# A change to a kernel

A Trainium2 kernel in Tile for eight cores. Each change is traced through the code before it is run; then its result is given, and at the end why.

## The inputs

From the reference program:

~~~python
D_MODEL = 2048
BATCH = 1
SEQ = 512
DEPTH = 1
CHUNK = 64
Q_BLOCK = 128
EPS = 1e-6
A_HEADS = 8
A_HEAD_DIM = 64
A_V_DIM = 2 * A_HEAD_DIM
A_WIDTH = A_HEADS * A_V_DIM
QK_COLS = A_HEADS * 2 * A_HEAD_DIM
G_GROUPS = 8
G_CHUNK = 128
G_GROUP_DIM = 128
G_WIDTH = G_GROUPS * G_GROUP_DIM
N_BRANCHES = 2
IN_COLS = 2 * QK_COLS + A_WIDTH + 2 * G_WIDTH + N_BRANCHES * D_MODEL
SPLITS = [QK_COLS, 2 * QK_COLS, 2 * QK_COLS + A_WIDTH, 2 * QK_COLS + A_WIDTH + 2 * G_WIDTH]
P_HEADS = 8
P_NKEYS = 128
P_NEXPERTS = P_NKEYS * P_NKEYS
P_KEY_DIM = 256
P_HALF = P_KEY_DIM // 2
P_TOPK = 16
P_TOKEN_BLOCK = 128
kernel_name = "hybrid_diffattn_gmlp_peer_block"
_first_inputs = setup_float32
_narrow_inputs = setup_float32
~~~

The reference program's inputs, by name, type and shape, before any split over the cores:

~~~text
x: bfloat16 [1, 512, 2048]
attn_norm: bfloat16 [1, 2048]
w_in: bfloat16 [1, 2048, 9216]
diff_lambda: bfloat16 [1, 4, 64]
diff_subln: bfloat16 [1, 128]
gmlp_norm: bfloat16 [1, 1024]
gmlp_ws: bfloat16 [1, 8, 128, 128]
gmlp_bs: bfloat16 [1, 8, 128]
w_branch_a: bfloat16 [1, 1024, 2048]
w_branch_b: bfloat16 [1, 1024, 2048]
w_out: bfloat16 [1, 2048, 2048]
ffn_norm: bfloat16 [1, 2048]
peer_wq: bfloat16 [1, 2048, 2048]
peer_subkeys: bfloat16 [1, 2, 128, 128]
peer_u: bfloat16 [1, 16384, 2048]
peer_v: bfloat16 [1, 16384, 2048]
final_norm: bfloat16 [2048]
~~~

## The kernel

This version passes the check below.

~~~python
from contextlib import ExitStack
import concourse.bass as bass
from concourse import mybir
from concourse.masks import make_identity
C8 = ("core_a", "core_b", "hbm")
ALU = mybir.AluOpType
AF = mybir.ActivationFunctionType
AX = mybir.AxisListType
BF = mybir.dt.bfloat16
F32 = mybir.dt.float32
U32 = mybir.dt.uint32
GROUPS = [list(range(8))]
EPS = 1e-6
def input_shard_spec():
    return {
        "gmlp_norm": (None, C8),
        "gmlp_ws": (None, C8, None, None),
        "gmlp_bs": (None, C8, None),
        "w_branch_a": (None, None, C8),
        "w_branch_b": (None, None, C8),
        "w_out": (None, None, C8),
        "ffn_norm": (None, C8),
        "peer_wq": (None, None, C8),
        "peer_u": (None, C8, None),
        "peer_v": (None, C8, None),
    }
def kernel(tc, ins, outs):
    nc = tc.nc
    V, S, T, G, SY = nc.vector, nc.scalar, nc.tensor, nc.gpsimd, nc.sync
    es = ExitStack()
    es.enter_context(tc.manual_schedule())
    def pool(name, bufs=1, **kw):
        return es.enter_context(tc.tile_pool(name=name, bufs=bufs, **kw))
    def xchg(out_ap, in_ap, stream=None, **pat):
        with tc.collective(replica_groups=GROUPS, shared_outs=[out_ap], sems=1, stream=stream) as cc:
            (recv,) = cc.sems
            n = cc.remote_dma_broadcast_einops(out_ap, in_ap, remote_sem=recv, **pat)
            cc.wait_inc(recv, n, acquire=[out_ap])
    def block(outs_, stream):
        cm = tc.collective(replica_groups=GROUPS, shared_outs=list(outs_), sems=len(outs_), stream=stream)
        cc = cm.__enter__()
        sems = list(cc.sems)
        def send(out_ap, in_ap, **pat):
            recv = sems.pop(0)
            n = cc.remote_dma_broadcast_einops(out_ap, in_ap, remote_sem=recv, **pat)
            cc.wait_inc(recv, n, acquire=[out_ap])
            if not sems:
                cm.__exit__(None, None, None)
        return send
    cp = pool("const")
    uvp = pool("uv", bufs=1)
    free = list(range(18))
    def slot():
        i = free.pop(0)
        return uvp.tile([128, 16, 128], BF, name=f"uv{i}", tag=f"uv{i}"), i
    hp = pool("hp")
    psp = pool("ps", bufs=8, space=bass.MemoryType.PSUM)
    def bank(dt=F32, shape=(128, 512)):
        return psp.tile(list(shape), dt, name="bank", tag="bank")
    attp_cm = tc.tile_pool(name="att", bufs=1)
    attp = attp_cm.__enter__()
    mid_cm = tc.tile_pool(name="mid", bufs=1)
    mid = mid_cm.__enter__()
    hv = [slice(f * 256, (f + 1) * 256) for f in range(2)]
    x = ins["x"]
    w_in = ins["w_in"]
    k512 = lambda t: t[:].rearrange("p a b -> p (a b)").rearrange("p (k c) -> p k c", c=512)
    k256 = lambda t: t[:].rearrange("p a b -> p (a b)").rearrange("p (k c) -> p k c", c=256)
    early_s = {}
    NT = 4
    def eslot(n):
        t, i = slot()
        early_s.setdefault(n, []).append(i)
        return t
    xT = [k512(eslot("x")) for _ in range(4)]
    xk = lambda k: xT[k // 4][:, k % 4, :]
    wg = [[k256(eslot(f"g{br}")) for _ in range(2)] for br in range(2)]
    wgk = lambda br, k, c0: wg[br][k // 8][:, k % 8, c0:c0 + 128]
    wk, wqq, wzv, wav, wu = [eslot(n) for n in ("k", "q", "zv", "av", "u")]
    (wba_, wba_s), (wbb_, wbb_s), (wo0_, wo0_s), (wo1_, wo1_s) = [slot() for _ in range(4)]
    wba, wbb, wo = k256(wba_), k256(wbb_), [k256(wo0_), k256(wo1_)]
    def xload(i):
        SY.dma_start_transpose(out=xT[i], in_=x[0, :, i * 512:(i + 1) * 512])
    gst = cp.tile([16, 128], BF, name="gst")
    xload(0)
    S.preload_act_table_set("natural_log_exp_and_others")
    pid_s = S.partition_id()
    S.dma_start(out=gst[:], in_=ins["attn_norm"][0, :].rearrange("(k p) -> k p", p=128))
    for i in range(4):
        S.dma_start(out=wg[0][i // 2][:, (i % 2) * 4:(i % 2) * 4 + 4, :],
                    in_=w_in[0, i * 512:(i + 1) * 512, bass.ds(pid_s * 256 + 5120, 256)].rearrange("(k p) c -> p k c", p=128))
    xload(1)
    pid = SY.partition_id()
    for i in range(2, 4):
        xload(i)
    pid_v = V.partition_id()
    def wload(dst, col, n=128, e=SY, k0=0, k1=16):
        e.dma_start(out=dst, in_=w_in[0, k0 * 128:k1 * 128, bass.ds((pid_s if e is S else pid) * n + col, n)]
                    .rearrange("(k p) c -> p k c", p=128))
    wload(wzv[:], 4096)
    wload(wu[:], 3072)
    xres = hp.tile([128, 2, 512], BF, name="xres", tag="xr")
    SY.dma_start_transpose(out=xres[:], in_=x[0, :, bass.ds(pid * 256, 256)])
    wsT = cp.tile([128, 128], BF, name="wsT")
    SY.dma_start_transpose(out=wsT[:].unsqueeze(1), in_=ins["gmlp_ws"][0, 0, :, :])
    skT = cp.tile([128, 2, 128], BF, name="skT")
    SY.dma_start_transpose(
        out=skT[:].rearrange("j p n -> j (p n)").unsqueeze(1),
        in_=ins["peer_subkeys"][0].rearrange("p n j -> (p n) j"),
    )
    wload(wqq[:], 0)
    lp = cp.tile([128, 256], BF, name="lp")
    SY.dma_start(out=lp[:], in_=ins["diff_lambda"][:].rearrange("o a b -> o (a b)").to_broadcast((128, 256)))
    gst2 = cp.tile([3, 128], BF, name="gst2")
    SY.dma_start(out=gst2[0:2, :], in_=ins["ffn_norm"][0, :].rearrange("(k p) -> k p", p=128))
    SY.dma_start(out=gst2[2:3, :], in_=ins["diff_subln"][0:1, :])
    gnb = cp.tile([128, 128], BF, name="gnb")
    SY.dma_start(out=gnb[:], in_=ins["gmlp_norm"][0:1, :].to_broadcast((128, 128)))
    bsr = cp.tile([128, 128], BF, name="bsr")
    V.memset(bsr[:], 0.0)
    SY.dma_start(out=bsr[0:1, :], in_=ins["gmlp_bs"][0, :, :])
    wload(wav[:], 2048)
    for i in range(2):
        wload(wg[1][i], 5120 + 2048, 256, SY, i * 8, i * 8 + 8)
    wpq = hp.tile([128, 16, 256], BF, name="wpq")
    uT, us = {}, {}
    def u_load(e):
        uT[e], us[e] = slot()
        SY.dma_start_transpose(out=uT[e][:], in_=ins["peer_u"][0, e * 128:(e + 1) * 128, :])
    def gate(dst, src):
        V.tensor_copy(out=dst, in_=src)
    ident = cp.tile([128, 128], BF, name="ident")
    make_identity(nc, ident[:])
    identf = cp.tile([128, 128], F32, name="identf")
    V.tensor_copy(out=identf[:], in_=ident[:])
    ones = cp.tile([128, 128], BF, name="ones")
    V.memset(ones[:], 1.0)
    onesf = cp.tile([128, 128], F32, name="onesf")
    V.memset(onesf[:], 1.0)
    mean = cp.tile([128, 1], F32, name="mean")
    V.memset(mean[:], 1.0 / 128)
    epst = cp.tile([128, 1], F32, name="epst")
    V.memset(epst[:], EPS)
    mhalf = cp.tile([128, 4], F32, name="mhalf")
    V.memset(mhalf[:], -0.5)
    pw = bank()
    for i in range(7):
        T.matmul(pw[:], lhsT=ones[:], rhs=ones[:].unsqueeze(1).to_broadcast((128, 4, 128)), start=True, stop=True)
    pg = bank(BF, (128, 1024))
    T.transpose(pg[:, 0:16], gst[:], ident[0:16, 0:16])
    gT = cp.tile([128, 16], F32, name="gT")
    V.tensor_copy(out=gT[:], in_=pg[:, 0:16])
    iob = cp.tile([128, 128], BF, name="iob")
    G.iota(iob[:], pattern=[[1, 128]], base=0, channel_multiplier=0, allow_small_or_imprecise_dtypes=True)
    io16 = cp.tile([128, 16], F32, name="io16")
    G.iota(io16[:], pattern=[[1, 16]], base=0, channel_multiplier=0, allow_small_or_imprecise_dtypes=True)
    sl8 = cp.tile([128, 8], F32, name="sl8")
    for h in range(8):
        V.memset(sl8[:, h:h + 1], 2.0 ** -(h + 1))
    slope = cp.tile([128, 1], F32, name="slope")
    V.tensor_copy(out=slope[:], in_=sl8[:, bass.ds(pid_v, 1)])
    tmpp_cm = tc.tile_pool(name="tmpp", bufs=1)
    tmpp = tmpp_cm.__enter__()
    rab = tmpp.tile([128, 2, 2, 256], F32, name="rab", tag="zg")
    ra, rb_ = rab[:, 0, :, :], rab[:, 1, :, :]
    pc = attp.tile([128, 1], F32, name="pc")
    G.iota(ra, pattern=[[256, 2], [0, 256]], base=0, channel_multiplier=0, allow_small_or_imprecise_dtypes=True)
    G.iota(rb_, pattern=[[0, 2], [1, 256]], base=0, channel_multiplier=0, allow_small_or_imprecise_dtypes=True)
    for i in range(2):
        G.iota(pc[i * 64:(i + 1) * 64, :], pattern=[[0, 1]], base=0, channel_multiplier=1, allow_small_or_imprecise_dtypes=True)
    km = [attp.tile([128, 512], BF, name=f"km{m}") for m in range(2)]
    qm = [attp.tile([128, 512], BF, name=f"qm{m}") for m in range(2)]
    oth = [slice(64, 128), slice(0, 64)]
    own_ = [slice(0, 64), slice(64, 128)]
    bia = [slice(64, 66), slice(0, 2)]
    def bias_rows():
        V.tensor_sub(out=rb_, in0=rb_, in1=ra)
        V.scalar_tensor_tensor(out=ra, in0=rb_, scalar=pc[:, 0:1], in1=ra, op0=ALU.mult, op1=ALU.add)
        for m in range(2):
            V.memset(km[m][oth[m], :], 0.0)
            V.memset(qm[m][oth[m], :], 1.0)
            V.tensor_scalar(out=km[m][bia[m], :], in0=ra[bia[m]].rearrange("p a b -> p (a b)"),
                            scalar1=slope[bia[m], 0:1], scalar2=None, op0=ALU.mult)
    dd = attp.tile([128, 128], F32, name="dd")
    G.iota(dd[:], pattern=[[1, 128]], base=0, channel_multiplier=-1, allow_small_or_imprecise_dtypes=True)
    corr = cp.tile([128, 128], BF, name="corr")
    def diag_rows():
        V.tensor_scalar(out=dd[:], in0=dd[:], scalar1=0.0, scalar2=-2.0, op0=ALU.max, op1=ALU.mult)
        V.tensor_scalar(out=corr[:], in0=dd[:], scalar1=slope[:, 0:1], scalar2=None, op0=ALU.mult)
        V.memset(corr[0:64, 64:128], -1e30)
    eb = cp.tile([16, 128], F32, name="eb")
    V.memset(eb[:], 1.0)
    G.affine_select(out=eb[:], in_=eb[:], pattern=[[1, 128]], compare_op=ALU.is_ge, fill=0.0, base=0, channel_multiplier=-8)
    G.affine_select(out=eb[:], in_=eb[:], pattern=[[-1, 128]], compare_op=ALU.is_ge, fill=0.0, base=7, channel_multiplier=8)
    sqp_cm = tc.tile_pool(name="sqp", bufs=8)
    sqp = sqp_cm.__enter__()
    def proj_part(ps, w, ks, cols=slice(0, 512)):
        for k in ks:
            T.matmul(ps[:, 0:cols.stop - cols.start], lhsT=w(k), rhs=xk(k)[:, cols], start=(k == 0), stop=(k == 15))
    def proj(w):
        ps = bank()
        proj_part(ps, lambda k: w[:, k, :], range(16))
        return ps
    zu = tmpp.tile([128, 512], BF, name="zu")
    ssx = bank()
    psg = [bank() for _ in range(2)]
    pair = lambda a, b: V.tensor_tensor(out=a[:], in0=a[:], in1=b[:], op=ALU.add)
    sqs = []
    def ssx_mm(k):
        T.matmul(ssx[:], lhsT=ones[:], rhs=sqs[k][:], start=(k == 0), stop=(k == 12))
    for k in range(16):
        sq = sqp.tile([128, 512], BF, name="sq")
        sqs.append(sq)
        if k % 4 == 0:
            V.tensor_tensor(out=sq[:], in0=xk(k), in1=xk(k), op=ALU.mult)
        else:
            S.activation(out=sq[:], in_=xk(k), func=AF.Square)
        V.tensor_scalar(out=xk(k), in0=xk(k), scalar1=gT[:, k:k + 1], scalar2=None, op0=ALU.mult)
        for c in range(2):
            proj_part(psg[c], lambda k: wgk(0, k, c * 128), [k])
        if k % 4 == 1 and k > 4:
            pair(sqs[k - 3], sqs[k - 2])
        if k % 4 == 2:
            if k > 4:
                pair(sqs[k - 6], sqs[k - 4])
            pair(sqs[k - 2], sqs[k - 1])
        if k % 4 == 3 and k > 4:
            ssx_mm(k - 7)
        if k == 7:
            S.copy(out=wk[0:1, 0, 0:1], in_=sqs[6][0:1, 0:1])
            wload(wk[:], 1024, 128, S)
    pair(sqs[14], sqs[15])
    pair(sqs[12], sqs[14])
    psk = bank()
    proj_part(psk, lambda k: wk[:, k, :], range(2))
    ssx_mm(12)
    proj_part(psk, lambda k: wk[:, k, :], range(2, 16))
    pb_ = bank()
    T.matmul(pb_[:, 0:128], lhsT=eb[:], rhs=eb[:], start=True, stop=True)
    bones = cp.tile([128, 128], F32, name="bones")
    V.tensor_copy(out=bones[:], in_=pb_[:, 0:128])
    bias_rows()
    diag_rows()
    r_bc = attp.tile([128, 512], F32, name="r_bc")
    S.activation(out=r_bc[:], in_=ssx[:], func=AF.Ln, scale=1.0 / 2048, bias=epst[:, 0:1])
    S.activation(out=r_bc[:], in_=r_bc[:], func=AF.Exp, scale=-0.5)
    S.preload_act_table_set("gelu_and_others")
    zg = tmpp.tile([128, 2, 512], BF, name="zg", tag="zg")
    th = attp.tile([128, 2, 2, 512], F32, name="th")
    for c in range(2):
        V.tensor_tensor(out=zg[:, c, :], in0=psg[c][:], in1=r_bc[:], op=ALU.mult)
    for m in range(2):
        V.tensor_tensor(out=km[m][own_[m], :], in0=psk[own_[m], :], in1=r_bc[own_[m], :], op=ALU.mult)
    rn_ps = bank()
    for tb in range(4):
        T.matmul(rn_ps[:, tb:tb + 1], lhsT=r_bc[:, tb * 128:(tb + 1) * 128], rhs=mean[:], start=True, stop=True)
    r_n = attp.tile([128, 4], F32, name="r_n")
    V.tensor_copy(out=r_n[:], in_=rn_ps[:, 0:4])
    for c in range(2):
        S.activation(out=th[:, 0, c, :], in_=zg[:, c, :], func=AF.Tanh, scale=0.5)
    def tok_mm(ps, w, tbs):
        for tb in tbs:
            for k in range(16):
                T.matmul(ps[:, tb * 128:(tb + 1) * 128], lhsT=xk(k)[:, tb * 128:(tb + 1) * 128], rhs=w[:, k, :],
                         start=(k == 0), stop=(k == 15))
    zvp = bank()
    tok_mm(zvp, wzv, range(4))
    u_sb = attp.tile([128, 512], BF, name="u_sb")
    gv = attp.tile([128, 4, 128], F32, name="gv")
    ssv = attp.tile([128, 4], F32, name="ssv")
    junk = attp.tile([128, 128], F32, name="junk")
    for tb in range(4):
        S.activation(out=gv[:, tb, :], in_=zvp[:, tb * 128:(tb + 1) * 128], func=AF.Gelu, scale=r_n[:, tb:tb + 1])
        V.scalar_tensor_tensor(out=junk[:], in0=gv[:, tb, :], scalar=1.0, in1=gv[:, tb, :], op0=ALU.mult, op1=ALU.mult,
                               accum_out=ssv[:, tb:tb + 1])
    ssv_all = attp.tile([128, 8, 4], F32, name="ssv_all")
    G.affine_select(out=wsT[:], in_=wsT[:], pattern=[[1, 128]], compare_op=ALU.is_ge, fill=0.0, base=0,
                    channel_multiplier=-1)
    gate(wbb[0:1, 0, 0:1], ssv[0:1, 0:1])
    SY.dma_start(out=wbb, in_=ins["w_branch_b"][0].rearrange("(k p) c -> p k c", p=128))
    SY.dma_start(out=wba, in_=ins["w_branch_a"][0].rearrange("(k p) c -> p k c", p=128))
    xchg(ssv_all[:], ssv[:], stream="s0", repeat="R p f -> S p R f")
    psu = proj(wu)
    free.extend(early_s["g0"] + early_s["k"] + early_s["zv"] + early_s["u"])
    for e in range(NT):
        u_load(e)
    V.tensor_tensor(out=zu[:], in0=psu[:], in1=r_bc[:], op=ALU.mult)
    S.activation(out=u_sb[:], in_=zu[:], func=AF.Gelu)
    S.preload_act_table_set("natural_log_exp_and_others")
    lt = attp.tile([128, 64], F32, name="lt")
    ld = attp.tile([128, 2], F32, name="ld")
    for i in range(2):
        V.scalar_tensor_tensor(out=lt[:], in0=lp[:, i * 128:i * 128 + 64], scalar=1.0, in1=lp[:, i * 128 + 64:i * 128 + 128],
                               op0=ALU.mult, op1=ALU.mult, accum_out=ld[:, i:i + 1])
    S.activation(out=ld[:], in_=ld[:], func=AF.Exp)
    nlam = cp.tile([128, 1], F32, name="nlam")
    V.scalar_tensor_tensor(out=nlam[:], in0=ld[:, 1:2], scalar=-0.2, in1=ld[:, 0:1], op0=ALU.add, op1=ALU.subtract)
    rv = attp.tile([128, 4], F32, name="rv")
    V.tensor_reduce(out=rv[:], in_=ssv_all[:].rearrange("p r f -> p f r"), axis=AX.X, op=ALU.add)
    V.tensor_scalar(out=rv[:], in0=rv[:], scalar1=1.0 / 1024, scalar2=EPS, op0=ALU.mult, op1=ALU.add)
    G.tensor_tensor(out=rv[:], in0=rv[:], in1=mhalf[:], op=ALU.pow)
    psq = bank()
    proj_part(psq, lambda k: wqq[:, k, :], range(16))
    for m in range(2):
        V.scalar_tensor_tensor(out=qm[m][own_[m], :], in0=psq[own_[m], :], scalar=0.125, in1=r_bc[own_[m], :],
                               op0=ALU.mult, op1=ALU.mult)
    pg2 = bank(BF, (128, 1024))
    T.transpose(pg2[:, 0:3], gst2[:], ident[0:3, 0:3])
    gT2 = cp.tile([128, 3], F32, name="gT2")
    V.tensor_copy(out=gT2[:], in_=pg2[:, 0:3])
    gsub = cp.tile([128, 1], F32, name="gsub")
    V.tensor_scalar(out=gsub[:], in0=gT2[:, 2:3], scalar1=0.8, scalar2=None, op0=ALU.mult)
    vz = attp.tile([128, 4, 128], BF, name="vz")
    def av_mm(i):
        avp = bank()
        tok_mm(avp, wav, (2 * i, 2 * i + 1))
        return avp
    def av_ev(i, avp):
        for tb in (2 * i, 2 * i + 1):
            V.tensor_scalar(out=vz[:, tb, :], in0=avp[:, tb * 128:(tb + 1) * 128], scalar1=r_n[:, tb:tb + 1], scalar2=None, op0=ALU.mult)
    pmp_cm = tc.tile_pool(name="pmp", bufs=2)
    pmp = pmp_cm.__enter__()
    mxs, Zs, pms, dgs, aTs = {}, {}, {}, {}, {}
    def att_s(qb):
        kv = (qb + 1) * 128
        mx = attp.tile([128, 2], F32, name=f"mx{qb}")
        Z = attp.tile([128, 2], F32, name=f"Z{qb}")
        pm = pmp.tile([128, 2, 512], BF, name="pm")
        sp = []
        for m in range(2):
            s_ps = bank()
            T.matmul(s_ps[:, 0:kv], lhsT=qm[m][:, qb * 128:kv], rhs=km[m][:, 0:kv], start=True, stop=False)
            T.matmul(s_ps[:, qb * 128:kv], lhsT=ident[:], rhs=corr[:], start=False, stop=True)
            sp.append(s_ps)
        for m in range(2):
            V.tensor_reduce(out=mx[:, m:m + 1], in_=sp[m][:, 0:kv], axis=AX.X, op=ALU.max)
            V.tensor_scalar(out=mx[:, m:m + 1], in0=mx[:, m:m + 1], scalar1=-1.0, scalar2=None, op0=ALU.mult)
            S.activation(out=pm[:, m, 0:kv], in_=sp[m][:, 0:kv], func=AF.Exp, bias=mx[:, m:m + 1], accum_out=Z[:, m:m + 1])
        Zs[qb], pms[qb] = Z, pm
    def att_d(qb):
        Z = Zs[qb]
        V.reciprocal(out=Z[:], in_=Z[:])
        V.tensor_tensor(out=Z[:, 1:2], in0=Z[:, 1:2], in1=nlam[:], op=ALU.mult)
        dg = pmp.tile([128, 2, 128], BF, name="dg")
        for m in range(2):
            V.tensor_scalar(out=dg[:, m, :], in0=ident[:], scalar1=Z[:, m:m + 1], scalar2=None, op0=ALU.mult)
        dgs[qb] = dg
    def att_a(qb):
        kv = (qb + 1) * 128
        pm, dg = pms[qb], dgs[qb]
        a_ps = bank()
        for kb in range(qb + 1):
            for m in range(2):
                T.matmul(a_ps[:, kb * 128:(kb + 1) * 128], lhsT=pm[:, m, kb * 128:(kb + 1) * 128], rhs=dg[:, m, :],
                         start=(m == 0), stop=(m == 1))
        aT = pmp.tile([128, 512], BF, name="aT")
        S.copy(out=aT[:, 0:kv], in_=a_ps[:, 0:kv])
        aTs[qb] = aT
    oT = [bank() for _ in range(2)]
    def att_o(qb):
        o = (qb % 2) * 128
        for kb in range(qb + 1):
            T.matmul(oT[qb // 2][:, o:o + 128], lhsT=vz[:, kb, :], rhs=aTs[qb][:, kb * 128:(kb + 1) * 128], start=(kb == 0), stop=(kb == qb))
    oab = hp.tile([128, 2, 8, 512], BF, name="oab", tag="hA")
    oa = attp.tile([128, 512], BF, name="oa")
    ob = attp.tile([128, 512], BF, name="ob")
    sqo = attp.tile([128, 512], BF, name="sqo")
    ro = attp.tile([128, 512], F32, name="ro")
    def oa_sq(f):
        S.activation(out=sqo[:, hv[f]], in_=oT[f][:, 0:256], func=AF.Square)
    def oa_half(f):
        sso = bank()
        T.matmul(sso[:, 0:256], lhsT=ones[:], rhs=sqo[:, hv[f]], start=True, stop=True)
        S.activation(out=ro[:, hv[f]], in_=sso[:, 0:256], func=AF.Ln, scale=1.0 / 128, bias=epst[:, 0:1])
        S.activation(out=ro[:, hv[f]], in_=ro[:, hv[f]], func=AF.Exp, scale=-0.5)
        V.scalar_tensor_tensor(out=oa[:, hv[f]], in0=oT[f][:, 0:256], scalar=gsub[:, 0:1], in1=ro[:, hv[f]], op0=ALU.mult, op1=ALU.mult)
        sendo(oab[:, 0, :, hv[f]], oa[:, hv[f]], repeat="R p f -> S p R f")
    avp = av_mm(0)
    att_s(0)
    av_ev(0, avp)
    avp = av_mm(1)
    att_d(0)
    att_s(1)
    vn = attp.tile([128, 4, 128], BF, name="vn")
    for tb in range(4):
        V.scalar_tensor_tensor(out=vn[:, tb, :], in0=gv[:, tb, :], scalar=rv[:, tb:tb + 1], in1=gnb[:], op0=ALU.mult, op1=ALU.mult)
    sendo = block([oab[:, 1, :, :], oab[:, 0, :, hv[0]], oab[:, 0, :, hv[1]]], "s1")
    av_ev(1, avp)
    att_a(0)
    att_d(1)
    att_s(2)
    g2 = bank()
    proj_part(g2, lambda k: wgk(1, k, 0), range(0, 8))
    att_o(0)
    att_a(1)
    sv = bank()
    T.matmul(sv[:], lhsT=ones[:], rhs=bsr[:].unsqueeze(1).to_broadcast((128, 4, 128)), start=True, stop=False)
    for tb in range(4):
        T.matmul(sv[:, tb * 128:(tb + 1) * 128], lhsT=vn[:, tb, :], rhs=wsT[:], start=False, stop=(tb == 3))
    V.tensor_tensor(out=ob[:], in0=sv[:], in1=u_sb[:], op=ALU.mult)
    sendo(oab[:, 1, :, :], ob[:], repeat="R p f -> S p R f")
    gate(wo[0][0:1, 0, 0:1], ob[0:1, 0:1])
    for i in range(2):
        SY.dma_start(out=wo[i], in_=ins["w_out"][0, i * 1024:(i + 1) * 1024, :].rearrange("(k p) c -> p k c", p=128))
    att_d(2)
    att_s(3)
    proj_part(g2, lambda k: wgk(1, k, 0), range(8, 16))
    att_o(1)
    oa_sq(0)
    att_a(2)
    att_d(3)
    zg2 = tmpp.tile([128, 2, 512], BF, name="zg2", tag="zg2")
    V.tensor_tensor(out=zg2[:, 0, :], in0=g2[:], in1=r_bc[:], op=ALU.mult)
    g3 = bank()
    proj_part(g3, lambda k: wgk(1, k, 128), range(4), hv[0])
    oa_half(0)
    gate(wpq[0:1, 0, 0:1], oa[0:1, 0:1])
    SY.dma_start(out=wpq[:], in_=ins["peer_wq"][0].rearrange("(k p) c -> p k c", p=128))
    proj_part(g3, lambda k: wgk(1, k, 128), range(4, 9), hv[0])
    att_o(2)
    att_a(3)
    proj_part(g3, lambda k: wgk(1, k, 128), range(9, 16), hv[0])
    V.tensor_tensor(out=zg2[:, 1, hv[0]], in0=g3[:, 0:256], in1=r_bc[:, hv[0]], op=ALU.mult)
    att_o(3)
    oa_sq(1)
    mT = [mid.tile([128, 2, 256], BF, name=f"mT{f}") for f in range(2)]
    mA = mid.tile([128, 8, 2, 512], BF, name="mA")
    xrg = mid.tile([128, 2, 512], F32, name="xrg")
    ghalf = mid.tile([128, 2], F32, name="ghalf")
    V.tensor_scalar(out=ghalf[:], in0=gT2[:, 0:2], scalar1=0.5, scalar2=None, op0=ALU.mult)
    two = lambda p: p[:].rearrange("p (c f) -> p c f", c=2)
    def branch_mm(br, f):
        ps = []
        for cb in range(2):
            pa = bank()
            for h in range(8):
                T.matmul(pa[:, 0:256], lhsT=(wba, wbb)[br][:, h, cb * 128:(cb + 1) * 128], rhs=oab[:, br, h, hv[f]],
                         start=(h == 0), stop=(h == 7))
            ps.append(pa)
        return ps
    def branch_ev(br, f, cb, pa):
        V.scalar_tensor_tensor(out=th[:, br, cb, hv[f]], in0=th[:, br, cb, hv[f]], scalar=1.0, in1=pa[:, 0:256],
                               op0=ALU.add, op1=ALU.mult)
    def merge(f, cb):
        V.tensor_tensor(out=mT[f][:, cb, :], in0=th[:, 0, cb, hv[f]], in1=th[:, 1, cb, hv[f]], op=ALU.add)
    pbs = branch_mm(1, 0)
    oa_half(1)
    S.preload_act_table_set("gelu_and_others")
    S.activation(out=th[:, 1, 0, :], in_=zg2[:, 0, :], func=AF.Tanh, scale=0.5)
    S.activation(out=th[:, 1, 1, hv[0]], in_=zg2[:, 1, hv[0]], func=AF.Tanh, scale=0.5)
    pas = branch_mm(0, 0)
    for cb in range(2):
        branch_ev(0, 0, cb, pas[cb])
    sendm = block([mA[:, :, :, hv[f]] for f in range(2)], "s0")
    for cb in range(2):
        branch_ev(1, 0, cb, pbs[cb])
        merge(0, cb)
    sendm(mA[:, :, :, hv[0]], mT[0][:], repeat="R p c f -> S p R c f")
    g3 = bank()
    proj_part(g3, lambda k: wgk(1, k, 128), range(16), hv[1])
    V.tensor_tensor(out=zg2[:, 1, hv[1]], in0=g3[:, 0:256], in1=r_bc[:, hv[1]], op=ALU.mult)
    S.activation(out=th[:, 1, 1, hv[1]], in_=zg2[:, 1, hv[1]], func=AF.Tanh, scale=0.5)
    for cb in range(2):
        S.activation(out=xrg[:, cb, :], in_=xres[:, cb, :], func=AF.Copy, scale=gT2[:, cb:cb + 1])
    pbs = branch_mm(1, 1)
    for cb in range(2):
        branch_ev(1, 1, cb, pbs[cb])
    pas = branch_mm(0, 1)
    for cb in range(2):
        branch_ev(0, 1, cb, pas[cb])
        merge(1, cb)
    sendm(mA[:, :, :, hv[1]], mT[1][:], repeat="R p c f -> S p R c f")
    free.extend(early_s["x"] + early_s["g1"] + early_s["q"] + early_s["av"] + [wba_s, wbb_s])
    x2f = th[:, 0, :, :]
    hs = [mid.tile([128, 2, 256], BF, name=f"hs{f}") for f in range(2)]
    sq2 = mid.tile([128, 2, 512], BF, name="sq2")
    x2b = mid.tile([128, 2, 512], BF, name="x2b")
    hAll = hp.tile([128, 8, 2, 512], BF, name="hAll", tag="hA")
    ss2A = hp.tile([128, 8, 4], F32, name="ss2A")
    sendh = None
    for f in range(2):
        if sendh is None:
            sendh = block([hAll[:, :, :, hv[0]], hAll[:, :, :, hv[1]], ss2A[:]], "s1")
        pos = []
        for cb in range(2):
            po = bank()
            for k in range(16):
                T.matmul(po[:, 0:256], lhsT=wo[k // 8][:, k % 8, cb * 128:(cb + 1) * 128],
                         rhs=mA[:, k // 2, k % 2, hv[f]], start=(k == 0), stop=(k == 15))
            V.scalar_tensor_tensor(out=hs[f][:, cb, :], in0=po[:, 0:256], scalar=ghalf[:, cb:cb + 1],
                                   in1=xrg[:, cb, hv[f]], op0=ALU.mult, op1=ALU.add)
            pos.append(po)
        sendh(hAll[:, :, :, hv[f]], hs[f][:], repeat="R p c f -> S p R c f")
        for cb in range(2):
            V.scalar_tensor_tensor(out=x2f[:, cb, hv[f]], in0=pos[cb][:, 0:256], scalar=0.5, in1=xres[:, cb, hv[f]],
                                   op0=ALU.mult, op1=ALU.add)
        S.activation(out=sq2[:, :, hv[f]], in_=x2f[:, :, hv[f]], func=AF.Square)
        S.copy(out=x2b[:, :, hv[f]], in_=x2f[:, :, hv[f]])
    free.extend([wo0_s, wo1_s])
    hch = lambda k: hAll[:, k // 2, k % 2, :]
    qps = [None, None]
    def q_mm(f, p):
        if p == 0:
            qps[f] = bank()
        for k in range(16):
            T.matmul(qps[f][:, p * 256:(p + 1) * 256], lhsT=wpq[:, k, p * 128:(p + 1) * 128], rhs=hch(k)[:, hv[f]],
                     start=(k == 0), stop=(k == 15))
    q_mm(0, 0)
    ss2p = bank()
    for tb in range(4):
        for cb in range(2):
            T.matmul(ss2p[:, tb:tb + 1], lhsT=sq2[:, cb, tb * 128:(tb + 1) * 128], rhs=ones[:, 0:1], start=(cb == 0), stop=(cb == 1))
    ss2 = mid.tile([128, 4], F32, name="ss2")
    V.tensor_copy(out=ss2[:], in_=ss2p[:, 0:4])
    sendh(ss2A[:], ss2[:], repeat="R p f -> S p R f")
    for e in range(NT, 16):
        u_load(e)
    x2n = hp.tile([128, 4, 256], BF, name="x2n", tag="xr")
    xp = bank(BF, (128, 4, 256))
    for tb in range(4):
        for cb in range(2):
            T.transpose(xp[:, tb, cb * 128:(cb + 1) * 128], x2b[:, cb, tb * 128:(tb + 1) * 128], ident[:])
    q_mm(0, 1)
    qp = hp.tile([128, 2, 512], BF, name="qp", tag="qx")
    S.copy(out=qp[:, :, hv[0]], in_=two(qps[0]))
    S.copy(out=x2n[:], in_=xp[:])
    r2n = hp.tile([128, 4], F32, name="r2n")
    V.tensor_reduce(out=r2n[:], in_=ss2A[:].rearrange("p r f -> p f r"), axis=AX.X, op=ALU.add)
    V.tensor_scalar(out=r2n[:], in0=r2n[:], scalar1=1.0 / 2048, scalar2=EPS, op0=ALU.mult, op1=ALU.add)
    G.tensor_tensor(out=r2n[:], in0=r2n[:], in1=mhalf[:], op=ALU.pow)
    q_mm(1, 0)
    sps = {}
    def score_mm(f):
        for tb in (2 * f, 2 * f + 1):
            sps[tb] = bank()
            for p in range(2):
                T.matmul(sps[tb][:, p * 128:(p + 1) * 128], lhsT=qp[:, p, tb * 128:(tb + 1) * 128], rhs=skT[:, p, :],
                         start=True, stop=True)
    score_mm(0)
    q_mm(1, 1)
    S.copy(out=qp[:, :, hv[1]], in_=two(qps[1]))
    r2bc = hp.tile([128, 512], F32, name="r2bc")
    rbp = bank()
    for tb in range(4):
        dgf = mid.tile([128, 128], F32, name=f"dgf{tb}")
        V.tensor_scalar(out=dgf[:], in0=identf[:], scalar1=r2n[:, tb:tb + 1], scalar2=None, op0=ALU.mult)
        T.matmul(rbp[:, tb * 128:(tb + 1) * 128], lhsT=onesf[:], rhs=dgf[:], start=True, stop=True)
    S.copy(out=r2bc[:], in_=rbp[:])
    pmp_cm.__exit__(None, None, None)
    sqp_cm.__exit__(None, None, None)
    tmpp_cm.__exit__(None, None, None)
    mid_cm.__exit__(None, None, None)
    attp_cm.__exit__(None, None, None)
    late_cm = tc.tile_pool(name="late", bufs=1, reuse_waits="tile")
    late = late_cm.__enter__()
    lw_cm = tc.tile_pool(name="lw", bufs=2, reuse_waits="tile")
    lw = lw_cm.__enter__()
    scs = []
    def score_ev(f):
        for tb in (2 * f, 2 * f + 1):
            sc = late.tile([128, 2, 128], F32, name=f"sc{tb}")
            S.copy(out=sc[:].rearrange("t p n -> t (p n)"), in_=sps[tb][:, 0:256])
            scs.append(sc)
    score_ev(0)
    ag = late.tile([128, 16, 512], BF, name="ag")
    wrec = [late.tile([16, 3, 8, 16], BF, name=f"wr{tb}") for tb in range(4)]
    grec = [late.tile([128, 8, 16, 16], BF, name=f"gr{tb}") for tb in range(4)]
    def u_mm(e):
        ps = bank()
        for k in range(16):
            T.matmul(ps[:], lhsT=uT[e][:, k, :], rhs=hch(k), start=(k == 0), stop=(k == 15))
        return ps
    def u_ev(e, ps):
        V.tensor_tensor(out=ag[:, e, :], in0=ps[:], in1=r2bc[:], op=ALU.mult)
    def u_gelu(e):
        S.activation(out=ag[:, e, :], in_=ag[:, e, :], func=AF.Gelu)
    def route(tb):
        sc = scs[tb]
        v16 = lw.tile([128, 2, 16], F32, name="v16")
        i16 = lw.tile([128, 2, 16], U32, name="i16")
        s2 = lw.tile([128, 2, 128], F32, name="s2")
        for p in range(2):
            V.max(out=v16[:, p, 0:8], in_=sc[:, p, :])
            yield
            V.max_index(out=i16[:, p, 0:8], in_max=v16[:, p, 0:8], in_values=sc[:, p, :])
            yield
            V.match_replace(out=s2[:, p, :], in_to_replace=v16[:, p, 0:8], in_values=sc[:, p, :], imm_value=-3.0e38)
            yield
            V.max(out=v16[:, p, 8:16], in_=s2[:, p, :])
            yield
            V.max_index(out=i16[:, p, 8:16], in_max=v16[:, p, 8:16], in_values=s2[:, p, :])
            yield
        i16b = lw.tile([128, 2, 16], BF, name="i16b")
        V.tensor_copy(out=i16b[:], in_=i16[:])
        yield
        cand = lw.tile([128, 16, 16], F32, name="cand")
        V.tensor_tensor(out=cand[:], in0=v16[:, 0, :].unsqueeze(2).to_broadcast((128, 16, 16)),
                        in1=v16[:, 1, :].unsqueeze(1).to_broadcast((128, 16, 16)), op=ALU.add)
        yield
        cf = cand[:].rearrange("t a b -> t (a b)")
        c16 = lw.tile([128, 16], F32, name="c16")
        p16 = lw.tile([128, 16], U32, name="p16")
        cand2 = lw.tile([128, 256], F32, name="cand2")
        V.max(out=c16[:, 0:8], in_=cf)
        yield
        V.max_index(out=p16[:, 0:8], in_max=c16[:, 0:8], in_values=cf)
        yield
        V.match_replace(out=cand2[:], in_to_replace=c16[:, 0:8], in_values=cf, imm_value=-3.0e38)
        yield
        V.max(out=c16[:, 8:16], in_=cand2[:])
        yield
        V.max_index(out=p16[:, 8:16], in_max=c16[:, 8:16], in_values=cand2[:])
        yield
        wsend = lw.tile([128, 48], BF, name="wsend")
        nm = lw.tile([128, 1], F32, name="nm")
        Zr = lw.tile([128, 1], F32, name="Zr")
        ex = lw.tile([128, 16], F32, name="ex")
        V.tensor_scalar(out=nm[:], in0=c16[:, 0:1], scalar1=r2n[:, tb:tb + 1], scalar2=-1.0, op0=ALU.mult, op1=ALU.mult)
        yield
        S.activation(out=ex[:], in_=c16[:], func=AF.Exp, scale=r2n[:, tb:tb + 1], bias=nm[:, 0:1], accum_out=Zr[:])
        V.reciprocal(out=Zr[:], in_=Zr[:])
        yield
        V.tensor_scalar(out=wsend[:, 0:16], in0=ex[:], scalar1=Zr[:, 0:1], scalar2=None, op0=ALU.mult)
        yield
        kk = lw.tile([128, 2, 16], U32, name="kk")
        V.tensor_scalar(out=kk[:, 0, :], in0=p16[:], scalar1=4, scalar2=None, op0=ALU.logical_shift_right)
        yield
        V.tensor_scalar(out=kk[:, 1, :], in0=p16[:], scalar1=15, scalar2=None, op0=ALU.bitwise_and)
        yield
        kf = lw.tile([128, 2, 16], F32, name="kf")
        V.tensor_copy(out=kf[:], in_=kk[:])
        yield
        oh = lw.tile([128, 32, 16], BF, name="oh")
        V.tensor_tensor(out=oh[:], in0=kf[:].rearrange("t p j -> t (p j)").unsqueeze(2).to_broadcast((128, 32, 16)),
                        in1=io16[:].unsqueeze(1).to_broadcast((128, 32, 16)), op=ALU.is_equal)
        yield
        oh4 = oh[:].rearrange("t (p j) k -> t p j k", p=2)
        V.tensor_tensor(out=oh4, in0=oh4, in1=i16b[:].unsqueeze(2).to_broadcast((128, 2, 16, 16)), op=ALU.mult)
        yield
        with nc.allow_low_precision("sums of one index each are exact in bf16"):
            V.tensor_reduce(out=wsend[:, 16:48], in_=oh[:], axis=AX.X, op=ALU.add)
            yield
        xchg(wrec[tb][:], wsend[:].rearrange("t (q j) -> t q j", q=3), rearrange="R (S a) q j -> S a q R j", sizes=dict(S=8), stream="s0")
    own = {}
    def owner_prep(tb):
        pt = bank(BF, (128, 1024))
        for q in range(3):
            T.transpose(pt[:, q * 16:(q + 1) * 16], wrec[tb][:, q, :, :].rearrange("a h j -> a (h j)"), ident[0:16, 0:16])
        wt = lw.tile([128, 3, 16], F32, name="wt")
        V.tensor_copy(out=wt[:].rearrange("p q a -> p (q a)"), in_=pt[:, 0:48])
        wtb = lw.tile([128, 16], BF, name="wtb")
        V.tensor_copy(out=wtb[:], in_=pt[:, 32:48])
        gs = lw.tile([128, 8, 16, 16], BF, name="gs")
        own[tb] = (wt, wtb, gs)
    def owner_build(tb, a8):
        wt, wtb, gs = own[tb]
        R = lw.tile([128, 8, 128], BF, name="R")
        L = lw.tile([128, 8, 128], BF, name="L")
        V.tensor_tensor(out=R[:], in0=iob[:].unsqueeze(1).to_broadcast((128, 8, 128)),
                        in1=wtb[:, a8 * 8:(a8 + 1) * 8].unsqueeze(2).to_broadcast((128, 8, 128)), op=ALU.is_equal)
        for i in range(8):
            a = a8 * 8 + i
            V.tensor_scalar(out=L[:, i, :], in0=iob[:], scalar1=wt[:, 1, a:a + 1], scalar2=wt[:, 0, a:a + 1],
                            op0=ALU.is_equal, op1=ALU.mult)
        return tb, a8, R, L
    def owner_mm(tb, a8, R, L):
        gs = own[tb][2]
        for h4 in range(2):
            gp = bank()
            for i in range(4):
                T.matmul(gp[:, i * 128:(i + 1) * 128], lhsT=R[:, h4 * 4 + i, :], rhs=L[:, h4 * 4 + i, :], start=True, stop=True)
            a4 = a8 * 2 + h4
            S.copy(out=gs[:].rearrange("p s i a -> p a (s i)")[:, a4 * 4:(a4 + 1) * 4, :],
                   in_=gp[:].rearrange("p (a f) -> p a f", a=4))
        if a8 == 1:
            xchg(grec[tb][:].rearrange("p r i a -> p r (i a)"), gs[:].rearrange("p s i a -> p s (i a)"),
                 rearrange="R p S f -> S p R f", stream="s1")
    vt = {}
    def v_load(e):
        vt[e], _ = slot()
        gate(vt[e][0:1, 0, 0:1], ag[0:1, e, 0:1])
        SY.dma_start(out=vt[e][:].rearrange("p a b -> p (a b)"), in_=ins["peer_v"][0, e * 128:(e + 1) * 128, :])
    def pump(gens, n):
        for _ in range(n):
            for g in gens:
                next(g, None)
    acts = {}
    def mk_act(tb, e0=0, e1=16):
        if tb not in acts:
            acts[tb] = lw.tile([128, 16, 128], BF, name="act")
        V.tensor_tensor(out=acts[tb][:, e0:e1, :].rearrange("p i (r a) -> p i r a", r=8),
                        in0=ag[:, e0:e1, tb * 128:(tb + 1) * 128].rearrange("p i (r a) -> p i r a", r=8),
                        in1=grec[tb][:, :, e0:e1, :].rearrange("p r i a -> p i r a"), op=ALU.mult)
    rts = [route(0), route(1)]
    built = []
    for e in range(16):
        ps = u_mm(e)
        if e == 0:
            score_mm(1)
            score_ev(1)
            x2o = hp.tile([128, 4, 256], BF, name="x2o", tag="qx")
            xchg(x2o[:], x2n[:], stream="s1", rearrange="R (S a) b c -> S (a R) b c", sizes=dict(S=8))
        free.append(us[e])
        for b_ in built:
            owner_mm(*b_)
        built = []
        if e < 8:
            pump(rts, 9)
            if e == 3:
                pump(rts, 40)
                rts = [route(2), route(3)]
            if e == 7:
                pump(rts, 40)
                for tb in range(2):
                    owner_prep(tb)
        else:
            if e in (11, 13):
                owner_prep((e - 7) // 2)
            built.append(owner_build((e - 8) // 2, e % 2))
        u_ev(e, ps)
        v_load(e)
        if e == 7:
            for i in range(8):
                u_gelu(i)
        if e > 7:
            u_gelu(e)
        if e == 14:
            mk_act(0, 0, 12)
    for b_ in built:
        owner_mm(*b_)
    mk_act(0, 12, 16)
    S.preload_act_table_set("natural_log_exp_and_others")
    gfin = cp.tile([128, 256], BF, name="gfin")
    SY.dma_start(out=gfin[:], in_=ins["final_norm"][:].rearrange("(d c) -> d c", d=8).unsqueeze(0).to_broadcast((16, 8, 256)))
    vv2 = lambda e: vt[e][:].rearrange("p a b -> p (a b)")
    vvh = lambda e: vv2(e).rearrange("p (D h c) -> p D h c", D=8, h=2)
    def v_mm(pv4, act, es_):
        for e in es_:
            for d in range(4):
                T.matmul(pv4[d][:], lhsT=act[:, e, :], rhs=vv2(e)[:, d * 512:(d + 1) * 512], start=(e == 0), stop=(e == 15))
    def v_out(pv4):
        part = late.tile([128, 2048], BF, name="part", tag="part")
        for d in range(4):
            if d % 2:
                V.tensor_copy(out=part[:, d * 512:(d + 1) * 512], in_=pv4[d][:])
            else:
                S.copy(out=part[:, d * 512:(d + 1) * 512], in_=pv4[d][:])
        rc = late.tile([128, 8, 256], BF, name="rc", tag="rc")
        xchg(rc[:], part[:], stream="s0", rearrange="R (S a) (D c) -> S (a D) R c", sizes=dict(S=8, D=8))
        return rc
    def summed(y, tb, rc, c0, n, ssf, ci):
        T.matmul(y[:, c0:c0 + n], lhsT=ident[:], rhs=x2o[:, tb, c0:c0 + n], start=True, stop=False)
        for r in range(8):
            T.matmul(y[:, c0:c0 + n], lhsT=ident[:], rhs=rc[:, r, :], start=False, stop=(r == 7))
        sqf = late.tile([128, 256], BF, name="sqf", tag="sqf")
        S.activation(out=sqf[:, 0:n], in_=y[:, c0:c0 + n], func=AF.Square, accum_out=ssf[:, ci:ci + 1])
    def summed_v(tb, rc):
        y = late.tile([128, 256], F32, name="ysum", tag="ysum")
        ssf = lw.tile([128, 2], F32, name="ssf")
        V.tensor_reduce(out=y[:], in_=rc[:].rearrange("p r c -> p c r"), axis=AX.X, op=ALU.add)
        V.tensor_tensor(out=y[:], in0=y[:], in1=x2o[:, tb, :], op=ALU.add)
        sqf = late.tile([128, 256], BF, name="sqf", tag="sqf")
        S.activation(out=sqf[:], in_=y[:], func=AF.Square, accum_out=ssf[:, 0:1])
        return y, ssf
    def finish(tb, y, ssf, nss, send=None):
        sp_ = bank()
        for i in range(nss):
            T.matmul(sp_[:, 0:1], lhsT=bones[:], rhs=ssf[:, i:i + 1], start=(i == 0), stop=(i == nss - 1))
        rf = lw.tile([128, 1], F32, name="rf")
        S.activation(out=rf[:], in_=sp_[:, 0:1], func=AF.Ln, scale=1.0 / 2048, bias=epst[:, 0:1])
        S.activation(out=rf[:], in_=rf[:], func=AF.Exp, scale=-0.5)
        yo = lw.tile([128, 256], BF, name="yo")
        V.scalar_tensor_tensor(out=yo[:], in0=y[:, 0:256], scalar=rf[:, 0:1], in1=gfin[:], op0=ALU.mult, op1=ALU.mult)
        if send is None:
            fin = lw.tile([128, 8, 256], BF, name="fin")
            xchg(fin[:], yo[:], stream="s1", repeat="R p f -> S p R f")
        else:
            send, fin = send
            for q in range(2):
                ps_ = slice(q * 64, (q + 1) * 64)
                send(fin[ps_], yo[ps_, :], repeat="R p f -> S p R f")
            for q in range(2):
                SY.dma_start(out=outs[0][0, tb * 128:(tb + 1) * 128, :].rearrange("(s a) (d c) -> a d s c", s=8, d=8)[q * 8:(q + 1) * 8]
                             .rearrange("a d s c -> (a d) s c"), in_=fin[q * 64:(q + 1) * 64])
            return
        SY.dma_start(out=outs[0][0, tb * 128:(tb + 1) * 128, :].rearrange("(s a) (d c) -> (a d) s c", s=8, d=8), in_=fin[:])
    rcs = {}
    for tb in range(3):
        pv4 = [bank() for _ in range(4)]
        mk_act(tb + 1)
        v_mm(pv4, acts[tb], range(0, 6))
        if tb:
            y, ssf = summed_v(tb - 1, rcs[tb - 1])
        v_mm(pv4, acts[tb], range(6, 11))
        if tb:
            finish(tb - 1, y, ssf, 1)
        v_mm(pv4, acts[tb], range(11, 16))
        rcs[tb] = v_out(pv4)
    tb = 3
    fin3 = lw.tile([128, 8, 256], BF, name="fin")
    rch = [late.tile([128, 8, 128], BF, name=f"rch{h}") for h in range(2)]
    part = late.tile([128, 2048], BF, name="part", tag="part")
    ph = part[:].rearrange("p (h D c) -> p h D c", h=2, D=8)
    y3 = bank()
    ssf3 = lw.tile([128, 2], F32, name="ssf")
    for h in range(2):
        for j, (d0, d1) in enumerate(((0, 4), (4, 8)) if h == 0 else ((0, 4), (4, 6), (6, 8))):
            pv = bank()
            n = (d1 - d0) * 128
            for e in range(16):
                T.matmul(pv[:, 0:n], lhsT=acts[3][:, e, :], rhs=vvh(e)[:, d0:d1, h, :], start=(e == 0), stop=(e == 15))
                if h == 0 and j == 0 and e == 10:
                    y, ssf = summed_v(2, rcs[2])
                if h == 0 and j == 1 and e == 11:
                    finish(2, y, ssf, 1)
                    send3 = block([rch[0][:], rch[1][:], fin3[0:64], fin3[64:128]], "s0")
            pvd = pv[:, 0:n].rearrange("p (D c) -> p D c", c=128)
            if (j + h) % 2:
                S.copy(out=ph[:, h, d0:d1, :], in_=pvd)
            else:
                V.tensor_copy(out=ph[:, h, d0:d1, :], in_=pvd)
        send3(rch[h][:], ph[:, h, :, :], rearrange="R (S a) D c -> S (a D) R c", sizes=dict(S=8))
        if h == 1:
            summed(y3, 3, rch[0], 0, 128, ssf3, 0)
    summed(y3, 3, rch[1], 128, 128, ssf3, 1)
    finish(3, y3, ssf3, 2, send=(send3, fin3))
    lw_cm.__exit__(None, None, None)
    late_cm.__exit__(None, None, None)
    es.close()
~~~

## The check

Each version is built for the chip and then run in the instruction-level simulator with its race detector on. The run must end, and the outputs must be finite and agree with the reference within bounds. A version can fail by a data race, a semaphore race, a deadlock, NaN or inf, wrong values, a read of memory that it has not written, or a refusal by the build. The simulator fills memory that was never written with NaN and refuses most reads of bytes that still belong to an earlier tile. Tile gives a tile its slot at its first write; tiles of one tag take their slots in the order in which the code first writes them, while other ready work may be reordered; a deadlock over slots is found when the kernel is built.

## Change 1, to the kernel above

~~~diff
--- before.py
+++ after.py
@@ -86,9 +86,11 @@
     S.preload_act_table_set("natural_log_exp_and_others")
     pid_s = S.partition_id()
     S.dma_start(out=gst[:], in_=ins["attn_norm"][0, :].rearrange("(k p) -> k p", p=128))
-    for i in range(4):
+    def gload(i):
         S.dma_start(out=wg[0][i // 2][:, (i % 2) * 4:(i % 2) * 4 + 4, :],
                     in_=w_in[0, i * 512:(i + 1) * 512, bass.ds(pid_s * 256 + 5120, 256)].rearrange("(k p) c -> p k c", p=128))
+    for i in range(3):
+        gload(i)
     xload(1)
     pid = SY.partition_id()
     for i in range(2, 4):
@@ -226,6 +228,8 @@
             pair(sqs[k - 2], sqs[k - 1])
         if k % 4 == 3 and k > 4:
             ssx_mm(k - 7)
+        if k == 3:
+            gload(3)
         if k == 7:
             S.copy(out=wk[0:1, 0, 0:1], in_=sqs[6][0:1, 0:1])
             wload(wk[:], 1024, 128, S)
@@ -390,7 +394,7 @@
     att_d(1)
     att_s(2)
     g2 = bank()
-    proj_part(g2, lambda k: wgk(1, k, 0), range(0, 8))
+    proj_part(g2, lambda k: wgk(1, k, 0), range(0, 10))
     att_o(0)
     att_a(1)
     sv = bank()
@@ -404,7 +408,7 @@
         SY.dma_start(out=wo[i], in_=ins["w_out"][0, i * 1024:(i + 1) * 1024, :].rearrange("(k p) c -> p k c", p=128))
     att_d(2)
     att_s(3)
-    proj_part(g2, lambda k: wgk(1, k, 0), range(8, 16))
+    proj_part(g2, lambda k: wgk(1, k, 0), range(10, 16))
     att_o(1)
     oa_sq(0)
     att_a(2)
@@ -412,14 +416,14 @@
     zg2 = tmpp.tile([128, 2, 512], BF, name="zg2", tag="zg2")
     V.tensor_tensor(out=zg2[:, 0, :], in0=g2[:], in1=r_bc[:], op=ALU.mult)
     g3 = bank()
-    proj_part(g3, lambda k: wgk(1, k, 128), range(4), hv[0])
+    proj_part(g3, lambda k: wgk(1, k, 128), range(9), hv[0])
     oa_half(0)
     gate(wpq[0:1, 0, 0:1], oa[0:1, 0:1])
     SY.dma_start(out=wpq[:], in_=ins["peer_wq"][0].rearrange("(k p) c -> p k c", p=128))
-    proj_part(g3, lambda k: wgk(1, k, 128), range(4, 9), hv[0])
+    proj_part(g3, lambda k: wgk(1, k, 128), range(9, 13), hv[0])
     att_o(2)
     att_a(3)
-    proj_part(g3, lambda k: wgk(1, k, 128), range(9, 16), hv[0])
+    proj_part(g3, lambda k: wgk(1, k, 128), range(13, 16), hv[0])
     V.tensor_tensor(out=zg2[:, 1, hv[0]], in0=g3[:, 0:256], in1=r_bc[:, hv[0]], op=ALU.mult)
     att_o(3)
     oa_sq(1)
@@ -725,10 +729,10 @@
         if e > 7:
             u_gelu(e)
         if e == 14:
-            mk_act(0, 0, 12)
+            mk_act(0, 0, 8)
     for b_ in built:
         owner_mm(*b_)
-    mk_act(0, 12, 16)
+    mk_act(0, 8, 16)
     S.preload_act_table_set("natural_log_exp_and_others")
     gfin = cp.tile([128, 256], BF, name="gfin")
     SY.dma_start(out=gfin[:], in_=ins["final_norm"][:].rearrange("(d c) -> d c", d=8).unsqueeze(0).to_broadcast((16, 8, 256)))
@@ -762,27 +766,20 @@
         sqf = late.tile([128, 256], BF, name="sqf", tag="sqf")
         S.activation(out=sqf[:], in_=y[:], func=AF.Square, accum_out=ssf[:, 0:1])
         return y, ssf
-    def finish(tb, y, ssf, nss, send=None):
+    def rstd(ssf, nss):
         sp_ = bank()
         for i in range(nss):
             T.matmul(sp_[:, 0:1], lhsT=bones[:], rhs=ssf[:, i:i + 1], start=(i == 0), stop=(i == nss - 1))
         rf = lw.tile([128, 1], F32, name="rf")
         S.activation(out=rf[:], in_=sp_[:, 0:1], func=AF.Ln, scale=1.0 / 2048, bias=epst[:, 0:1])
         S.activation(out=rf[:], in_=rf[:], func=AF.Exp, scale=-0.5)
+        return rf
+    def finish(tb, y, ssf, nss):
+        rf = rstd(ssf, nss)
         yo = lw.tile([128, 256], BF, name="yo")
         V.scalar_tensor_tensor(out=yo[:], in0=y[:, 0:256], scalar=rf[:, 0:1], in1=gfin[:], op0=ALU.mult, op1=ALU.mult)
-        if send is None:
-            fin = lw.tile([128, 8, 256], BF, name="fin")
-            xchg(fin[:], yo[:], stream="s1", repeat="R p f -> S p R f")
-        else:
-            send, fin = send
-            for q in range(2):
-                ps_ = slice(q * 64, (q + 1) * 64)
-                send(fin[ps_], yo[ps_, :], repeat="R p f -> S p R f")
-            for q in range(2):
-                SY.dma_start(out=outs[0][0, tb * 128:(tb + 1) * 128, :].rearrange("(s a) (d c) -> a d s c", s=8, d=8)[q * 8:(q + 1) * 8]
-                             .rearrange("a d s c -> (a d) s c"), in_=fin[q * 64:(q + 1) * 64])
-            return
+        fin = lw.tile([128, 8, 256], BF, name="fin")
+        xchg(fin[:], yo[:], stream="s1", repeat="R p f -> S p R f")
         SY.dma_start(out=outs[0][0, tb * 128:(tb + 1) * 128, :].rearrange("(s a) (d c) -> (a d) s c", s=8, d=8), in_=fin[:])
     rcs = {}
     for tb in range(3):
@@ -798,32 +795,47 @@
         rcs[tb] = v_out(pv4)
     tb = 3
     fin3 = lw.tile([128, 8, 256], BF, name="fin")
-    rch = [late.tile([128, 8, 128], BF, name=f"rch{h}") for h in range(2)]
-    part = late.tile([128, 2048], BF, name="part", tag="part")
-    ph = part[:].rearrange("p (h D c) -> p h D c", h=2, D=8)
+    NC = (192, 64)
+    rch = [late.tile([128, 8, NC[h]], BF, name=f"rch{h}") for h in range(2)]
+    ph = [late.tile([128, 8, NC[h]], BF, name=f"ph{h}") for h in range(2)]
+    vvq = lambda e: vv2(e).rearrange("p (D q c) -> p D q c", D=8, q=4)
     y3 = bank()
     ssf3 = lw.tile([128, 2], F32, name="ssf")
+    rows = [slice(q * 32, (q + 1) * 32) for q in range(4)]
+    for q in range(4):
+        pv = bank()
+        for e in range(16):
+            T.matmul(pv[:], lhsT=acts[3][:, e, :], rhs=vvq(e)[:, :, q, :], start=(e == 0), stop=(e == 15))
+            if q == 0 and e == 10:
+                y, ssf = summed_v(2, rcs[2])
+            if q == 1 and e == 11:
+                finish(2, y, ssf, 1)
+                send3 = block([rch[0][:], rch[1][:]] + [fin3[r] for r in rows], "s0")
+        pvd = pv[:].rearrange("p (D c) -> p D c", c=64)
+        if q < 3:
+            if q % 2:
+                V.tensor_copy(out=ph[0][:, :, q * 64:(q + 1) * 64], in_=pvd)
+            else:
+                S.copy(out=ph[0][:, :, q * 64:(q + 1) * 64], in_=pvd)
+            if q == 2:
+                send3(rch[0][:], ph[0][:], rearrange="R (S a) D c -> S (a D) R c", sizes=dict(S=8))
+        else:
+            V.tensor_copy(out=ph[1][:, 0:4, :], in_=pvd[:, 0:4, :])
+            S.copy(out=ph[1][:, 4:8, :], in_=pvd[:, 4:8, :])
+            send3(rch[1][:], ph[1][:], rearrange="R (S a) D c -> S (a D) R c", sizes=dict(S=8))
+    yg = late.tile([128, 256], F32, name="yg")
+    yo = lw.tile([128, 256], BF, name="yo")
+    c0 = 0
     for h in range(2):
-        for j, (d0, d1) in enumerate(((0, 4), (4, 8)) if h == 0 else ((0, 4), (4, 6), (6, 8))):
-            pv = bank()
-            n = (d1 - d0) * 128
-            for e in range(16):
-                T.matmul(pv[:, 0:n], lhsT=acts[3][:, e, :], rhs=vvh(e)[:, d0:d1, h, :], start=(e == 0), stop=(e == 15))
-                if h == 0 and j == 0 and e == 10:
-                    y, ssf = summed_v(2, rcs[2])
-                if h == 0 and j == 1 and e == 11:
-                    finish(2, y, ssf, 1)
-                    send3 = block([rch[0][:], rch[1][:], fin3[0:64], fin3[64:128]], "s0")
-            pvd = pv[:, 0:n].rearrange("p (D c) -> p D c", c=128)
-            if (j + h) % 2:
-                S.copy(out=ph[:, h, d0:d1, :], in_=pvd)
-            else:
-                V.tensor_copy(out=ph[:, h, d0:d1, :], in_=pvd)
-        send3(rch[h][:], ph[:, h, :, :], rearrange="R (S a) D c -> S (a D) R c", sizes=dict(S=8))
-        if h == 1:
-            summed(y3, 3, rch[0], 0, 128, ssf3, 0)
-    summed(y3, 3, rch[1], 128, 128, ssf3, 1)
-    finish(3, y3, ssf3, 2, send=(send3, fin3))
+        summed(y3, 3, rch[h], c0, NC[h], ssf3, h)
+        V.tensor_tensor(out=yg[:, c0:c0 + NC[h]], in0=y3[:, c0:c0 + NC[h]], in1=gfin[:, c0:c0 + NC[h]], op=ALU.mult)
+        c0 += NC[h]
+    V.tensor_scalar(out=yo[:], in0=yg[:], scalar1=rstd(ssf3, 2)[:, 0:1], scalar2=None, op0=ALU.mult)
+    for r in rows:
+        send3(fin3[r], yo[r, :], repeat="R p f -> S p R f")
+    for q, r in enumerate(rows):
+        (SY, S)[q % 2].dma_start(out=outs[0][0, tb * 128:(tb + 1) * 128, :].rearrange("(s a) (d c) -> a d s c", s=8, d=8)[q * 4:(q + 1) * 4]
+                                 .rearrange("a d s c -> (a d) s c"), in_=fin3[r])
     lw_cm.__exit__(None, None, None)
     late_cm.__exit__(None, None, None)
     es.close()
~~~

### Trace

1. The diff, in order.
 - `gload(i)` replaces the loop: three loads of `wg[0]` go out early, and `gload(3)` (second half of `wg[0][1]`) goes out at `k == 3` on the S queue.
 - `g2` is split 10+6 and the first `g3` is split 9+4+3: two PSUM banks, `wg[1]`.
 - `mk_act(0, ...)` is split 8+8: `acts[0]`, `ag`, `grec[0]`.
 - `finish` loses `send`; `rstd` is split out (tags `bank`, `rf`).
 - The tail for `tb = 3`: `rch0/rch1` become 192 and 64 columns, new tiles `ph0`, `ph1`, `yg`, a second `yo`, four quarter passes through `bank()`, a six-semaphore block on "s0", four row sends and four output DMAs on SY and S.

2. Is `wg[0][1][:, 4:8]` written before it is read? `wgk(0, k, c0)` takes `wg[0][k // 8][:, k % 8, ...]`, so chunks 4..7 of tile 1 are first read at k = 12. `gload(3)` is traced at the end of trip k = 3, nine trips earlier. At k = 0, 3 and 8 the reads touch tile 0 chunk 0, tile 0 chunk 3 and tile 1 chunk 0, loaded by `gload(0)`, `gload(0)` and `gload(2)`. The name `gload` and `pid_s` both exist by then. On the S queue its neighbours are the square of k = 3 and that of k = 5, which do not depend on it. The dependency is recorded and holds.

3. Do the new splits cover each k once? g2: 0..9, then 10..15. g3: 0..8, 9..12, 13..15. `start=(k == 0)` and `stop=(k == 15)` fire once each. The groups of `att_o`, `att_a` and `sso` in between use other banks, so no `first_mm` clears the bits of g2 or g3. Order of first writes within tag `bank` is as before.

4. `mk_act(0, 0, 8)` at e = 14 needs `ag` chunks 0..7 after gelu (done at e = 7) and `grec[0]`, whose exchange follows `owner_mm(0, 1)` at e = 10. The rest, 8..15, comes after the loop, when `u_gelu(15)` has been traced. Chunks 0..15 are each written once before `v_mm`.

5. Semaphores of the tail. `block([rch[0][:], rch[1][:]] + [fin3[r] for r in rows], "s0")` takes 6; the sends are rch0 at q = 2, rch1 at q = 3, and four rows, popping 6 in the listed order, after which `cm.__exit__` runs. Counts agree, and `finish(2)` uses "s1". The block opens at q = 1, e = 11, before the first send at q = 2.

6. Shapes and PSUM. `vvq(e)[:, :, q, :]` is 8 x 64 = 512 columns, one full fp32 bank. q = 0, 1, 2 fill columns 0, 64, 128 of `ph[0]`; q = 3 fills all eight D of `ph[1]`, four by V and four by S. So columns 0..191 of each D go through rch0, 192..255 through rch1. `summed` runs with c0 = 0, n = 192 and then c0 = 192, n = 64. The second `start=True` clears only the bits of y3's bank; the Trainium skill's PSUM page says data stay, and the first group is complete. `yg` columns 0..191 and 192..255 are both written before `yo`. Four slices of 32 rows match `[q * 4:(q + 1) * 4]` times d = 8. `V.tensor_tensor` has one PSUM input, which is legal.

7. Slots: tag `fin` (two slots) holds fin of tb 0, 1, 2 and then fin3; fin3's slot is freed by tb 1's output DMA. `yo` and `rf` rotate over two. None of these waits on a later tile.

8. Does the grown `late` pool fit? Bytes per partition, each tile rounded up to 32.
 - const: 256-byte tiles gst, wsT, gst2, gnb, bsr, ident, ones, iob, corr = 2304; 512-byte tiles skT, lp, identf, onesf, eb, bones, gfin = 3584; gT and io16 = 128; mean, epst, mhalf, sl8, slope, nlam, gT2, gsub = 256. Sum 6272.
 - uv: 18 x 4096 = 73728.
 - hp: xr 2048, wpq 8192, hA 16384, ss2A 128, qx 2048, r2n 32, r2bc 2048. Sum 30880.
 - Standing total 110880.

9. lw, per buffer: v16 128, i16 128, s2 1024, i16b 64, cand 1024, c16 64, p16 64, cand2 1024, wsend 96, nm 32, Zr 32, ex 64, kk 128, kf 128, oh 1024, wt 192, wtb 32, gs 4096, R 2048, L 2048, act 4096, ssf 32, rf 32, yo 512, fin 4096. Sum 22208; two buffers 44416.

10. late before: sc 4096, ag 16384, wr 3072, gr 16384, part 4096, rc 4096, sqf 512, ysum 1024, rch 4096. Sum 53760. Total before: 110880 + 44416 + 53760 = 209056.
 late after: rch0 3072 + rch1 1024 is unchanged at 4096; `part` keeps its tag because `v_out` still uses it; `ph0` 3072, `ph1` 1024 and `yg` 1024 are new. Growth 5120, total 214176.

11. The limit. The Trainium skill's SBUF page gives 224 KiB active minus 16 KiB for the descriptor scratch, about 208 KiB = 212992. Before, 3936 bytes were free, consistent with a passing build; after, the sum is 1184 bytes over. Can other storage shrink? `att`, `mid`, `tmpp`, `sqp` and `pmp` are closed before `late` opens, so they are already left out. The old tail reused tag `part` for `ph`; the new one puts it under fresh tags, and each tag of a `bufs=1` pool has a slot of its own. Nothing printed releases one tag's bytes to another within `late`.

12. Weighing: orders, semaphores, indices and operands close in steps 2 to 7. The space of steps 8 to 11 does not: the sum exceeds the usable partition by 1184 bytes, met at build time before any run. The remaining doubt is the exactness of the "about 208 KiB" figure and of the padding. The forecast is a refusal for lack of SBUF space.

Verdict before the run: the build refuses it (chance of passing: 27 in 100).

### Result

The version was refused by the build.

~~~text
ValueError: Not enough space for pool "lw" with 43.375 kb per partition, max_allocated=0 in MemoryType.SB. There was 42.0625 kb per partition left
Pool allocated at kernel.py:653
~~~

## Trying a fix

Steps 8 to 11 found it: pool "lw" wants 43.375 kb, the 44416 bytes counted, with 42.0625 kb left, 1344 bytes short rather than 1184. Tiles `ph0` and `ph1` fit exactly into the `part` slot, which `v_out` still needs; reusing it returns 4096 bytes.

~~~diff
--- before.py
+++ after.py
@@ -798,5 +798,6 @@
     NC = (192, 64)
     rch = [late.tile([128, 8, NC[h]], BF, name=f"rch{h}") for h in range(2)]
-    ph = [late.tile([128, 8, NC[h]], BF, name=f"ph{h}") for h in range(2)]
+    part = late.tile([128, 2048], BF, name="part", tag="part")
+    ph = [part[:, 0:1536].rearrange("p (D c) -> p D c", D=8), part[:, 1536:2048].rearrange("p (D c) -> p D c", D=8)]
     vvq = lambda e: vv2(e).rearrange("p (D q c) -> p D q c", D=8, q=4)
     y3 = bank()
~~~

The shortage of 1344 bytes becomes a margin of 2752, with `yg` kept. The two views are disjoint: 8 x 192 and 8 x 64 columns fill 2048. The first write into `part` must again wait for the send of `v_out(2)`, as in the passing kernel, and that send waits for nothing later. What remains is a fault hidden by the refused build, such as the 32-row sends or the six-semaphore block, so passing is likely but not certain. Chance of passing: 84 in 100.

The patched version passed the check.

The pass confirms that sharing the `part` slot closes the 1344-byte shortage. It does not measure the forecast margin of 2752 bytes, and the patched version was not run on a chip. The patch cures the fault, since the allocation really is smaller. It gives up separate storage: the first write into `part` again waits for the send of `v_out(2)`, as before the change. `yg` could share the tag `ysum`, but its 1024 bytes alone would not suffice.

## Why change 1 failed

The deciding rule comes from the code's naming and Tile's pools: within one pool and without `offset=`, tiles of one tag share its slots, and tiles of distinct tags do not. The limit comes from the message. Before the change `ph` was a view of `part`, and the partition had 3776 bytes to spare; the growth of 5120 bytes in `late` used them up, and the pool opened after it, `lw`, was the one refused.

On a chip. The build refuses this version, so no program exists and nothing reaches a chip.

The trace in hindsight. The forecast was right, and by the real cause: steps 8 to 11 decided it. Step 9's total for `lw` and step 10's "Growth 5120" hold.

Step 11 is off by 160 bytes in two places. "3936 bytes were free" should be 3776, and "1184 bytes over" should be 1344. Step 12 repeats the 1184 and is off by the same amount. The printed tiles recount to the trace's sums (169760 bytes before `lw`), so the 160 bytes lie outside the printed allocations or in the limit, taken from the skill page's approximate 208 KiB.

The result settles the outcome that step 12 held in doubt: the space was short. It does not show whether the page's figure itself is exact. Steps 2 to 7 are not tested by this refusal, but the patched version keeps the code they cleared, apart from the storage of `ph`, and passes.

To carry over. When a rewritten tail replaces a view of an existing tag by tiles under new tags, count each new tag at its size times its `bufs` and add up the whole partition in bytes, including the pools opened later, since the refusal may name one of those.
